# A change to a kernel

A Trainium2 kernel in Tile. Each change is traced through the code before it is run; then its result is given, and at the end why.

## The inputs

From the reference program:

~~~python
D_MODEL = 1024
BATCH = 1
SEQ = 256
DEPTH = 2
PLE_DIM = 256
DIFF_HEADS = 8
DIFF_HEAD_DIM = 64
DIFF_V_DIM = 2 * DIFF_HEAD_DIM
MLA_HEADS = 8
MLA_Q_RANK = 384
MLA_KV_RANK = 256
MLA_NOPE_DIM = 64
MLA_ROPE_DIM = 32
MLA_V_DIM = 64
ROPE_THETA = 10000.0
REL_BUCKETS = 32
REL_MAX_DIST = 128
DENSE_FF = 2816
N_EXPERTS = 8
TOP_K = 2
EXPERT_FF = 3584
EXPERT_BLOCK = 128
Q_BLOCK = 128
EPS = 1e-5
DEEPNORM_ALPHA = (2.0 * DEPTH) ** 0.25
DEEPNORM_BETA = (8.0 * DEPTH) ** -0.25
N_DENSE = (DEPTH + 1) // 2
N_MOE = DEPTH // 2
DIFF_Q_COLS = DIFF_HEADS * 2 * DIFF_HEAD_DIM
DIFF_K_COLS = DIFF_HEADS * 2 * DIFF_HEAD_DIM
DIFF_V_COLS = DIFF_HEADS * DIFF_V_DIM
GATE_COLS = 2 * D_MODEL
IN_SIZES = (DIFF_Q_COLS, DIFF_K_COLS, DIFF_V_COLS, MLA_Q_RANK, MLA_KV_RANK, MLA_ROPE_DIM, GATE_COLS)
IN_SPLIT_IDX = [sum(IN_SIZES[:j + 1]) for j in range(len(IN_SIZES) - 1)]
IN_COLS = sum(IN_SIZES)
D_FF = 2816
A_CHUNK = 128
A_GROUPS = 4
A_GROUP_DIM = 128
B_WINDOW = 128
C_HEADS = 4
def setup_inputs(seed=0):
    out = dict(first_inputs(seed))
    for name, value in second_inputs(seed + 1).items():
        if name != "x":
            out[name + "_2"] = value
    return out
def setup_inputs(seed=0):
    import zlib
    import numpy as np
    out = dict(_drawn_inputs(seed))
    spreads = {}
    factors = {'mla_kv_norm_g': 3.198, 'attn_sinks_2': 3.117, 'b_gate': 4.577}
    for name, (base, spread) in spreads.items():
        noise = np.random.default_rng([zlib.crc32(name.encode()), seed]).standard_normal(out[name].shape)
        drawn = base * np.exp(spread * noise) if base else spread * noise
        out[name] = __import__('jax').numpy.asarray(drawn.astype(out[name].dtype))
    for name, factor in factors.items():
        out[name] = (out[name] * factor).astype(out[name].dtype)
    return out
~~~

## The kernel

This version passes the check below. Parts that the changes do not touch are left out, as marked.

~~~python
import math
from contextlib import ExitStack, contextmanager
import numpy as np
import concourse.bacc as bacc
import concourse.bass as bass
import concourse.tile as tile
from concourse import mybir
from concourse.bass_utils import run_bass_kernel_spmd
F32 = mybir.dt.float32
F32R = mybir.dt.float32r
BF16 = mybir.dt.bfloat16
I32 = mybir.dt.int32
# ... lines 13 to 15 left out
P = 128
D = 1024
# ... lines 18 to 20 left out
SPLIT_BUFS = 6
LEAD = 2
# ... lines 23 to 33 stand in the diff
SB_EVERY = (2, 3)
SC_EVERY = 4
# ... lines 36 to 41 left out
LEAD_END = 5
LEAD_START = 5
# ... lines 44 to 50 stand in the diff
def host_constants():
    c = {}
# ... lines 53 to 64 left out
    half = 16
# ... lines 66 to 70 left out
    kk = np.arange(2 * P)
# ... lines 72 to 79 left out
    for off in (0, P):
        rows = []
# ... lines 82 to 98 left out
GAIN_AT = {}
# ... lines 100 to 110 left out
def small_operands(h):
# ... lines 112 to 119 left out
    by_key = pos.reshape(2, 4, 32).transpose(1, 0, 2).reshape(4, 64)
    si = np.concatenate([np.repeat(by_key, 32, 0), np.broadcast_to(pos, (P, 256)), pos.reshape(2, P).T], 1)
# ... lines 122 to 129 stand in the diff
        for ci, (a, b) in enumerate(chunks(n)):
            add((key, ci), name, idx, a, b)
    for i in range(2):
        for ci in range(6):
            add((i, "qkv", ci), "w_in", (i,), ci * 512, ci * 512 + 512)
        for ci in range(2):
# ... lines 136 to 138 left out
        full((i, "ukv"), "w_ukv", (i,), D)
        add((i, "ga", 1), "w_in", (i,), 4256, 4768)
        add((i, "gb", 0), "w_in", (i,), 4768, 5280)
        full((i, "bd"), "w_branch_diff", (i,), D)
        add((i, "gb", 1), "w_in", (i,), 5280, 5792)
        full((i, "bm"), "w_branch_mla", (i,), D)
        full((i, "wo"), "w_out", (i,), D)
        for ci in range(2):
            add((i, "pp", ci), "w_ple_proj", (i,), ci * 512, ci * 512 + 512)
        for ci in range(2):
            add((i, "pg", ci), "w_ple_gate", (i,), ci * 512, ci * 512 + 512)
        if i == 0:
            for ci, (a, b) in enumerate(chunks(2816)):
                add(("f1", ci), "dense_w1", (0,), a, b)
                add(("f3", ci), "dense_w3", (0,), a, b)
            full("f2", "dense_w2", (0,), D)
# ... lines 155 to 163 stand in the diff
            for ci, (a, b) in enumerate(chunks(2816)):
                add((l, tag, "a", ci), wi, (l,), a, b)
                add((l, tag, "b", ci), wi, (l,), 2816 + a, 2816 + b)
            full((l, tag, "o"), wo, (l,), D)
        ffn("F1", "ffn1_w_in_2", "ffn1_w_out_2")
        for key, a, b in (("au", 0, 512), ("av", 512, 1024), ("bq", 1024, 1536), ("bkv", 1536, 1792),
                          ("cq", 1792, 2304), ("ck", 2304, 2816), ("cv0", 2816, 3328), ("cv1", 3328, 3840),
                          ("cg0", 3840, 4352), ("cg1", 4352, 4864)):
            add((l, key), "w_in_2", (l,), a, b)
        for bi, br in enumerate(("a", "b", "c")):
# ... lines 174 to 176 left out
            full((l, "br" + br), "w_branch_%s_2" % br, (l,), D)
        full((l, "WO"), "w_out_2", (l,), D)
        ffn("F2", "ffn2_w_in_2", "ffn2_w_out_2")
    return out
def part_rows(n):
    return 2 if n > 256 else 4
# ... lines 183 to 189 stand in the diff
        g = []
        for k in range(0, kc, step):
            lk = min(step, kc - k)
# ... lines 193 to 209 stand in the diff
        self.loads = []
        self.splits = []
        self.index = {}
        self.next_load = 0
# ... lines 214 to 275 stand in the diff
            self.load()
# ... lines 277 to 294 stand in the diff
            hv = h[:, :sk * n].rearrange("p (k n) -> p k n", k=sk)
            lv = l[:, :sk * n].rearrange("p (k n) -> p k n", k=sk)
            i1 = nc.scalar.copy(hv, src)
            i2 = nc.vector.tensor_tensor(out=lv, in0=src, in1=hv.bitcast(F32), op=OP.subtract)
            if j == 0:
                m.tc.keep_in_program_order(i1)
            if self.pin:
                self.pin = False
                m.tc.keep_in_program_order(i2)
            self.ready[j] = (hv, lv)
            if last:
# ... lines 306 to 313 stand in the diff
        self.later = []
    def defer(self, fn, after=2):
        self.later.append([after, fn])
    def tick(self):
        for e in self.later:
            e[0] -= 1
        while self.later and self.later[0][0] <= 0:
            self.later.pop(0)[1]()
    def flush(self):
        while self.later:
            self.later.pop(0)[1]()
    def gemm(self, key, xT, hurry=False):
        m = self.m
        nc = m.nc
        ps = m.pmm.tile([P, 512], F32, name="mm", tag="mm")
        units = m.stream.index[key]
        for s in units:
            if hurry and s == units[-min(HURRY_AT, len(units))]:
                yield HURRY
            yield s
            li, kk, sk, k0, n, kc, last = m.stream.splits[s]
            wh, wl = m.stream.ready[s]
            for j in range(sk):
                k = k0 + j
# ... lines 338 to 341 left out
                nc.tensor.matmul(o, xl, wh[:, j, :], start=False, stop=(k == kc - 1))
            self.tick()
# ... lines 344 to 354 stand in the diff
                    m.nc.tensor.matmul(ps[c * 64:c * 64 + 64, :n], xT(k), w[:, c, j, :], start=(k == 0),
                                       stop=(k == kc - 1))
            m.stream.free(li)
            self.tick()
        return ps
def tview(groups):
    return lambda k: (groups[k // 4][:, 0, k % 4, :], groups[k // 4][:, 1, k % 4, :])
class Model:
    def __init__(self, tc, I, out, stop=None):
        self.tc = tc
        self.nc = tc.nc
        self.I = I
# ... lines 367 to 371 left out
    def after(self, *engines):
        with ExitStack() as cx:
            last = {}
# ... lines 375 to 391 left out
    def side(self, gen, every):
# ... lines 393 to 395 left out
    def side_tick(self):
        if not self.sides:
            return
        h = self.sides[0]
        h[2] += 1
        if h[2] >= h[1]:
            h[2] = 0
            self.side_step()
# ... lines 404 to 410 left out
    def drain(self, h):
        while h[0] is not None:
            self.side_step()
    def run_pair(self, g0, g1):
        S = self.stream
        def nxt(g):
# ... lines 417 to 420 left out
        cur = [nxt(g0), (BRK, 2)]
        gens = [g0, g1]
# ... lines 423 to 425 left out
        def step(i):
# ... lines 427 to 438 left out
        while cur[0] != DONE or cur[1] != DONE:
            d = pos[0] - pos[1]
            if cur[0] == HURRY:
                step(0)
            elif cur[1] == HURRY:
                step(1)
            elif isinstance(cur[1], tuple) and (d >= cur[1][1] or cur[0] == DONE or (cur[0] == BRK and d > 0)):
                step(1)
            elif isinstance(cur[0], int) and d < (cur[1][1] if isinstance(cur[1], tuple) else lead[0]):
                step(0)
            elif isinstance(cur[1], int) and d > 0:
                step(1)
            elif cur[0] == BRK and isinstance(cur[1], tuple):
                step(0)
            else:
                raise AssertionError((cur, pos))
# ... lines 455 to 463 stand in the diff
        return self.pst.tile(shape, dtype, name=name, tag="st")
    def kvt(self, shape, dtype=F32, name="kv"):
        return self.pkv.tile(shape, dtype, name=name, tag="kv")
    def sm(self, n, dtype=F32, name="sm"):
        return self.psm.tile([P, n], dtype, name=name, tag="sm")
    def aux(self, shape=(P, 512), name="aux"):
        return self.paux.tile(list(shape), F32, name=name, tag="aux")
    def bcast(self, row, n=D, name="bc"):
        t = self.A([P, n], F32, name=name) if n > 512 else self.st([P, n], F32, name=name)
        self.nc.gpsimd.dma_start(t, row.partition_broadcast(P))
        return t
# ... lines 475 to 482 left out
        for c1, c0 in ((-0.703952253, 0.703952253 * 2.38924456), (-0.50000012, 1.50000036)):
# ... lines 484 to 494 left out
    def meansq(self, st, n=1):
# ... lines 496 to 502 left out
    def T(self, src, k0, nk, gain=None, scale=None, dst=None):
        nc = self.nc
        tp = self.aux((P, 4, P), name="tp")
# ... lines 506 to 527 left out
    def Tplain(self, src, cols, width, dst, on_act):
        nc = self.nc
        tp = self.aux((P, 4, P), name="tp")
# ... lines 531 to 533 left out
        if on_act:
            nc.scalar.copy(dst, tp[:width, :n, :])
        else:
            nc.vector.tensor_copy(dst, tp[:width, :n, :])
    def staged(self, stages, n):
        for s in range(n + len(stages) - 1):
            for d in reversed(range(len(stages))):
                g = s - d
                if 0 <= g < n and stages[d] is not None:
                    stages[d](g)
            yield
    def plan(self):
# ... lines 546 to 568 stand in the diff
        self.c1 = c1
        self.ident = c1[:, :P]
# ... lines 571 to 574 left out
        nc.sync.dma_start(c1[:, :P], I["c1"][:, :P])
        self.X = []
        for t in range(2):
            x = self.A([P, D], F32, name="x0")
            for c in range(2 - t):
                w = D // (2 - t)
                nc.sync.dma_start(x[:, c * w:(c + 1) * w], I["x"][0, t * P:(t + 1) * P, c * w:(c + 1) * w])
# ... lines 582 to 592 left out
    def setup_side(self):
        nc, I = self.nc, self.I
        c1 = self.c1
# ... lines 596 to 603 left out
        for _ in range(SETUP_WAIT):
# ... lines 605 to 621 left out
        for i in range(2):
            r0, _ = GAIN_AT["diff_subln_g"]
# ... lines 624 to 634 left out
        for i in range(2):
            li = 0.8 - 0.6 * math.exp(-0.3 * i)
# ... lines 637 to 711 left out
        for kb, half in jobs:
# ... lines 713 to 732 left out
    def softmax_rows(self, s_ps, bias, rows, mx, sums, keys, init=None):
        nc = self.nc
        for ps, b, sb, c in rows:
# ... lines 736 to 739 left out
        nm = self.sm(n, name="nm")
        nc.vector.tensor_scalar(out=nm, in0=mx[:, :n], scalar1=-1.0, scalar2=None, op0=OP.mult)
        for ps, b, sb, c in rows:
            nc.scalar.activation(sb, sb, AF.Exp, bias=nm[:, c:c + 1], scale=1.0, accum_out=sums[:, c:c + 1])
        return nm
    def diff_attention(self, t, i, qT, kTs, vs, o):
        nc = self.nc
        nk = t + 1
        G = 4 // nk
        n = 8 // G
        keys = nk * P
        st = [{} for _ in range(n)]
# ... lines 752 to 761 left out
        def soft(g):
# ... lines 763 to 766 left out
            rows = [(d["s"][m][:, hh, :], self.bias[t](g * G + hh), d["a"][m][:, hh, :], m * G + hh)
# ... lines 768 to 786 left out
                    nc.tensor.transpose(d["tp"][:, hh * nk + kb, :], d["a"][0][:, hh, kb * P:(kb + 1) * P], self.ident)
# ... lines 788 to 819 left out
    def plain_attention(self, t, score_mm, bias, v_of, oT, nh, banks, init=None, sink=None):
        nc = self.nc
        nk = t + 1
        per = 4 // nk
        G = per * banks
        n = nh // G
        keys = nk * P
        st = [{} for _ in range(n)]
# ... lines 828 to 834 left out
        def soft(g):
# ... lines 836 to 839 left out
            rows = []
# ... lines 841 to 843 left out
            nm = self.softmax_rows(None, None, rows, mx, d["sum"], keys,
# ... lines 845 to 868 left out
                        nc.tensor.transpose(d["tp"][b][:, j * nk + kb, :], d["a"][b][:, j, kb * P:(kb + 1) * P],
                                            self.ident)
# ... lines 871 to 887 left out
        def out(g):
            d = st[g]
            n = per // 2
            for b in range(banks):
                k0 = (b * (nh // banks) + g * per) // 2
# ... lines 893 to 896 left out
    def layernorm(self, z, st, g, b, stats=None):
# ... lines 898 to 918 left out
    def ln_T(self, th, x, piece, gain=None):
        xg = [self.A([P, 2, 4, P], F32R, name="tg"), None]
        with self.tc.high_priority(offset=EV_PRIO):
# ... lines 922 to 931 left out
        if key not in self.sh:
# ... lines 933 to 949 left out
    def thread1(self, t):
        nc, I = self.nc, self.I
        th = Thread(self)
# ... lines 953 to 959 left out
        for i in range(2):
# ... lines 961 to 978 left out
            if t == 0 and i == 0:
                self.drain(self.t5)
# ... lines 981 to 1040 left out
            def toa(c):
                self.drain(da)
# ... lines 1043 to 1066 left out
            def tob():
                self.drain(ma[0])
# ... lines 1069 to 1152 left out
    def ffn_up(self, th, ka, kb, xT, rstd, n=2816):
        nc = self.nc
        hg = []
        for ci, c0 in enumerate(range(0, n, 512)):
# ... lines 1157 to 1174 left out
        ps = self.aux(name="lgp")
# ... lines 1176 to 1195 left out
    def routing(self):
        nc = self.nc
        lg = self.lg
        rank = self.pc.tile([P, 2, 8], F32, name="rank")
# ... lines 1200 to 1216 left out
        ps = self.aux(name="posp")
# ... lines 1218 to 1235 left out
        self.eid = self.pc.tile([P, 8], I32, name="eid")
        nc.vector.tensor_copy(self.eid, er)
# ... lines 1238 to 1246 stand in the diff
        nc.vector.tensor_scalar(out=g[:, 0:2], in0=ex, scalar1=1.0, scalar2=None, op0=OP.add)
        nc.vector.reciprocal(g[:, 0:2], g[:, 0:2])
# ... lines 1249 to 1264 left out
        nc.vector.tensor_scalar(out=cr[:, :BIG], in0=cr[:, :BIG], scalar1=-64.0, scalar2=None, op0=OP.add)
        cm = self.sm(1, name="cm")
        nc.vector.tensor_reduce(out=cm, in_=cr, axis=AX.X, op=OP.max)
# ... lines 1268 to 1281 stand in the diff
        for t in range(2):
# ... lines 1283 to 1289 stand in the diff
                for j in range(4):
                    k = c * 4 + j
                    for t in range(2):
                        nc.tensor.matmul(p[:, j, :], self.XM[t][:, k * P:(k + 1) * P], s[:, t, :], start=(t == 0),
                                         stop=(t == 1))
                gp.append(p)
                yield
                if c == 0:
                    nc.scalar.copy(sT, tp[:, 0:2, :])
            for p in gp:
                d = self.A([P, 2, 4, P], F32R, name="xe")
                nc.scalar.copy(d[:, 0], p)
                nc.vector.tensor_tensor(out=d[:, 1], in0=p, in1=d[:, 0].bitcast(F32), op=OP.subtract)
                xg.append(d)
        else:
            yield
            nc.scalar.copy(sT, tp[:, 0:2, :])
            tf = self.token_of_slot(tp)
            ti = self.sm(1, I32, name="toki")
            nc.vector.tensor_copy(ti, tf)
            rows = self.A([P, D], F32, name="rows")
            nc.gpsimd.indirect_dma_start(out=rows, out_offset=None, in_=self.xrows[:, :],
                                         in_offset=bass.IndirectOffsetOnAxis(ap=ti[:, 0:1], axis=0))
            for _ in range(GATHER_WAIT):
                yield
            for c in range(2):
                xg.append(self.A([P, 2, 4, P], F32R, name="xe"))
                self.T(rows, 4 * c, 4, dst=xg[c])
                yield
        self.EX[r] = (xg, sT)
    def token_of_slot(self, tp):
        nc = self.nc
        w = self.st([P, 2, P], name="tokw")
        for t in range(2):
            nc.vector.scalar_tensor_tensor(out=w[:, t, :], in0=self.iota, scalar=float(t * P), in1=tp[:, t, :],
                                           op0=OP.add, op1=OP.mult)
        tf = self.sm(1, name="tokf")
        nc.vector.tensor_reduce(out=tf, in_=w.rearrange("p t n -> p (t n)"), axis=AX.X, op=OP.add)
# ... lines 1328 to 1334 stand in the diff
        tp = self.aux((P, 4, P), name="ohp")
        for t in range(2):
# ... lines 1337 to 1347 stand in the diff
        rows = self.st([P, 512], F32, name="rows")
        nc.gpsimd.indirect_dma_start(out=rows, out_offset=None,
                                     in_=self.xrows[:, :].rearrange("t (h n) -> (t h) n", h=2),
                                     in_offset=bass.IndirectOffsetOnAxis(ap=ti[:, 0:1], axis=0))
        for _ in range(GATHER_WAIT):
            yield
        x = self.A([P, 4, 2, 64], F32, name="xs")
        self.Tplain(rows, [rows[:, j * P:(j + 1) * P] for j in range(4)], P, x.rearrange("p j h n -> p j (h n)"), True)
# ... lines 1356 to 1371 stand in the diff
        nc = self.nc
# ... lines 1373 to 1379 stand in the diff
        nc = self.nc
        xg, sT = self.EX.pop(r)
        xT = tview(xg)
        hg = []
        side = None
        for ci in range(7):
            ps = yield from th.gemm((r, "e1", ci), xT)
            sl = self.st([P, 512], name="sl")
            nc.scalar.activation(sl, ps, AF.Silu)
            ps = yield from th.gemm((r, "e3", ci), xT)
            h = self.st([P, 512], name="h")
            nc.vector.tensor_tensor(out=h, in0=sl, in1=ps, op=OP.mult)
            hg.append(None)
            def tr(ci=ci, h=h, hg=hg):
                hg[ci] = self.T(h, 0, 4)
            th.defer(tr, 2)
            if ci == GATHER_AT and nxt is not None:
                side = self.gather_side(nxt)
        for ci in range(2):
            ps = yield from th.gemm((r, "e2", ci), lambda k: tview(hg)(k))
            y = self.A([P, 2, 512], F32R, name="y")
            nc.scalar.copy(y[:, 0, :], ps)
            nc.vector.tensor_tensor(out=y[:, 1, :], in0=ps, in1=y[:, 0, :].bitcast(F32), op=OP.subtract)
            def scatter(t, ci=ci, y=y):
                p = self.aux(name="scp")
                nc.tensor.matmul(p, sT[:, t, :], y[:, 0, :], start=True, stop=False)
                nc.tensor.matmul(p, sT[:, t, :], y[:, 1, :], start=False, stop=True)
                self.add_rows(t, ci * 512, ci * 512 + 512, p, r)
            th.defer(lambda f=scatter: f(0), 2)
# ... lines 1409 to 1422 stand in the diff
                if ci == 6:
                    nc.gpsimd.memset(h[64:P, :], 0.0)
                if ci % 4 == 0:
                    hT.append(self.A([P, 2, 4, 2, 64], F32, name="hT"))
            sl = self.st([P, 512], name="sl")
            nc.scalar.activation(sl[64:P, :], ps[0:64, :], AF.Silu)
            nc.vector.tensor_tensor(out=h[odd * 64:odd * 64 + 64, :], in0=sl[64:P, :], in1=ps[64:P, :], op=OP.mult)
            if odd or ci == 6:
                def tr(h=h, d=hT[-1], j=ci // 2 % 2):
                    self.Tplain(h, [h[:, q * P:(q + 1) * P] for q in range(4)], P,
# ... lines 1433 to 1439 stand in the diff
        ps = yield from th.gemm_pair((r, 7), hk)
        y = self.A([P, 2, 512], F32R, name="y")
        nc.scalar.copy(y[:, 0, :], ps)
# ... lines 1443 to 1455 stand in the diff
        tb = self.st([P, 6], F32, name="otab")
        ot = self.st([P, 3, 2, 8], name="ovt")
        s = self.kvt([P, 2, P], name="oh2")
        xg = [self.A([P, 4, P], name="oxe") for _ in range(2)]
        sT = self.A([P, 2, P], name="osT")
        hT = [self.A([P, 8, P], name="ohT") for _ in range(4)]
        wr = [self.A([P, 4, 256], name="owr") for _ in range(3)]
# ... lines 1463 to 1470 stand in the diff
            nc.vector.tensor_tensor(out=ot[:, 0], in0=ot[:, 0], in1=off[:, None, :].to_broadcast([P, 2, 8]), op=OP.add)
# ... lines 1472 to 1474 left out
            with tc.For_i(0, 8, 1) as e:
                nc.sync.dma_start(tb, self.dtab[bass.ds(e, 1)].rearrange("a p n -> (a p) n"))
                self.onehot(s, self.iota, lambda t: tb[:, t:t + 1], lambda t: tb[:, 2 + t:3 + t])
                for c in range(2):
                    p = self.aux((P, 4, P), name="gp")
# ... lines 1480 to 1486 stand in the diff
                def prod(w, rows, c0, lhs):
                    ps = self.pmm.tile([P, 512], F32, name="mm", tag="mm")
                    n = rows // P
                    for k in range(0, n, 4):
                        r = wr[turn[0] % 3]
                        turn[0] += 1
                        v = I[w].rearrange("(e g p k n) -> e g p k n", e=8, p=P, k=4, n=512)
                        g = c0 // 512 * (n // 4) + k // 4
                        nc.sync.dma_start(r, v[bass.ds(e, 1), g, :, :, c0 % 512:c0 % 512 + 256].rearrange(
# ... lines 1496 to 1500 left out
                for ci in range(14):
                    p1 = prod("expert_w1", D, ci * 256, lambda k: xg[k // 4][:, k % 4, :])
                    nc.scalar.activation(sl, p1[:, :256], AF.Silu)
                    p3 = prod("expert_w3", D, ci * 256, lambda k: xg[k // 4][:, k % 4, :])
# ... lines 1505 to 1507 left out
                for ci in range(4):
                    ps = prod("expert_w2", 3584, ci * 256, lambda k: hT[k // 8][:, k % 8, :])
                    nc.scalar.copy(y, ps[:, :256])
                    for t in range(2):
                        p = self.aux(name="scp")
                        nc.tensor.matmul(p[:, :256], sT[:, t, :], y, start=True, stop=True)
# ... lines 1514 to 1519 stand in the diff
        al = []
        for c in range(2):
            a = self.A([P, 4, 256], F32, name="alibi")
            self.tc.keep_in_program_order(nc.sync.dma_start(a, I["alibi"][:, c * 4:c * 4 + 4, :]))
            al.append(a)
        self.alibi = lambda h: al[h // 4][:, h % 4, :]
        self.decay = self.A([P, 2, 4, P], F32, name="decay")
        self.tc.keep_in_program_order(nc.sync.dma_start(self.decay, I["decay"]))
    def rms_stats(self, x, cols=D):
# ... lines 1529 to 1546 left out
    def thread2(self, t):
        nc, I = self.nc, self.I
        th = Thread(self)
# ... lines 1550 to 1558 left out
        def residual(key, hg, scale, nxt, hurry=False):
# ... lines 1560 to 1575 left out
        for l in range(2):
# ... lines 1577 to 1612 left out
            def start_swa():
                self.Tplain(bk, [bk[:, 0, :]], P, bkT, True)
                per = 4 // (t + 1)
# ... lines 1616 to 1623 left out
                sk = lay["sink"]
# ... lines 1625 to 1639 left out
            for c in range(2):
                ps = yield from th.gemm((l, "cv%d" % c), xT)
                nc.scalar.activation(cv[:, 2 * c:2 * c + 2, :].rearrange("p h e -> p (h e)"), ps, AF.Copy,
                                     scale=rs[:, 0:1])
# ... lines 1644 to 1655 left out
            for bi, br in enumerate("abc"):
# ... lines 1657 to 1665 left out
                if br == "a":
                    self.drain(sa)
                    yg = [self.T(ya, 0, 4, scale=0.5)]
                elif br == "b":
                    self.drain(sb[0])
                    yg = [ybT]
                else:
                    self.drain(sc)
# ... lines 1674 to 1701 left out
    def layer2_consts(self, l):
        nc, I = self.nc, self.I
# ... lines 1704 to 1717 left out
        for _ in range(3):
# ... lines 1719 to 1724 left out
        tp = self.aux(name="bstp")
# ... lines 1726 to 1739 left out
        ps = self.aux((P, 4, P), name="gmp")
# ... lines 1741 to 1789 left out
    def build(self, stop=None):
        tc = self.tc
        nc = self.nc
        with ExitStack() as cx:
# ... lines 1794 to 1803 left out
            self.pmm = pool("mm", 3, space=bass.MemoryType.PSUM)
            self.paux = pool("aux", 5, space=bass.MemoryType.PSUM)
            self.pd = pool("dram", 1, space=bass.MemoryType.DRAM)
# ... lines 1807 to 1811 left out
            self.XM, self.XA, self.EX = [None, None], [None, None], {}
            self.lg = self.pc.tile([P, 2, 8], F32, name="lgt")
            self.dtab = self.pd.tile([8, P, 6], F32, name="dtab")
            self.xrows = self.pd.tile([2 * P, D], F32, name="xrows")
# ... lines 1816 to 1822 stand in the diff
_INS = ["x", "p", "positions", "rel_bias_table", "w_in", "b_gate", "lambda_q1", "lambda_k1", "lambda_q2", "lambda_k2",
        "diff_subln_g", "mla_q_norm_g", "w_uq", "mla_kv_norm_g", "w_ukv", "w_branch_diff", "w_branch_mla", "w_out",
        "ln_mix_g", "ln_mix_b", "dense_w1", "dense_w3", "dense_w2", "router_w", "expert_w1", "expert_w3", "expert_w2",
        "w_ple_gate", "w_ple_proj", "ln_ffn_g", "ln_ffn_b", "ffn1_norm_2", "ffn1_w_in_2", "ffn1_w_out_2",
# ... lines 1827 to 1829 left out
def build(inputs):
# ... lines 1831 to 1833 left out
    SHAPES.update({n: a.shape for n, a in host.items()})
# ... lines 1835 to 1848 left out
~~~

## The check

Each version is built for the chip and then run in the instruction-level simulator with its race detector on. The run must end, and the outputs must be finite and agree with the reference within bounds. A version can fail by a data race, a semaphore race, a deadlock, NaN or inf, wrong values, a read of memory that it has not written, or a refusal by the build. The simulator fills memory that was never written with NaN and refuses most reads of bytes that still belong to an earlier tile. Tile gives a tile its slot at its first write; tiles of one tag take their slots in the order in which the code first writes them, while other ready work may be reordered; a deadlock over slots is found when the kernel is built.

## Change 1, to the kernel above

~~~diff
--- before.py
+++ after.py
@@ -23,11 +23,8 @@
 SLOTS = 23
 KV_BUFS = 4
 STAGES = 8
-SM_N = 2
-SM_END = 7
 TOA = 3
 TOB = 3
-SMALL_AT = 1
 EV_PRIO = 100
 DA_EVERY = (2, 2)
 SA_EVERY = 2
@@ -44,7 +41,9 @@
 HURRY_AT = 3
 AHEAD = 5
 BIG = 5
-ORDER = (0, 5, 1, 6, 2, 7, 3, 4)
+SMALL_FROM = 12
+SMALL_TO = 20
+SPLIT_LEAD = 2.5
 BRK = "brk"
 HURRY = "hurry"
 DONE = "done"
@@ -122,8 +121,8 @@
     return {"sf": np.ascontiguousarray(sf), "si": np.ascontiguousarray(si)}
 def weight_plan():
     out = []
-    def add(key, name, idx, c0, c1, small=0):
-        out.append((key, name, idx, c0, c1, small))
+    def add(key, name, idx, c0, c1):
+        out.append((key, name, idx, c0, c1))
     def chunks(n):
         return [(c, min(c + 512, n)) for c in range(0, n, 512)]
     def full(key, name, idx, n):
@@ -155,9 +154,8 @@
         else:
             for e in range(8):
                 for ci in range(7):
-                    small = [SM_N if SMALL_AT <= 7 * e + ci < SM_END else 0 for j in range(2)]
-                    add((e, "e1", ci), "expert_w1", (0, e), ci * 512, ci * 512 + 512, small[0])
-                    add((e, "e3", ci), "expert_w3", (0, e), ci * 512, ci * 512 + 512, small[1])
+                    add((e, "e1", ci), "expert_w1", (0, e), ci * 512, ci * 512 + 512)
+                    add((e, "e3", ci), "expert_w3", (0, e), ci * 512, ci * 512 + 512)
                 full((e, "e2"), "expert_w2", (0, e), D)
     for l in range(2):
         def ffn(tag, wi, wo):
@@ -183,7 +181,7 @@
 def weight_groups(shapes):
     out = []
     end = {}
-    for key, name, idx, c0, c1, small in weight_plan():
+    for key, name, idx, c0, c1 in weight_plan():
         kc = shapes[name][-2] // P
         n = c1 - c0
         step = 2 * part_rows(n)
@@ -193,17 +191,32 @@
             at = end.get(name, 0)
             g.append((at, k, lk))
             end[name] = at + P * lk * n
-        out.append((key, name, idx, c0, n, kc, small, g))
+        out.append((key, name, idx, c0, n, kc, g))
     return out, end
 def packed_weights(h):
     plan, end = weight_groups({n: a.shape for n, a in h.items()})
     packs = {n: np.empty(m, h[n].dtype) for n, m in end.items()}
-    for key, name, idx, c0, n, kc, small, groups in plan:
+    for key, name, idx, c0, n, kc, groups in plan:
         w = h[name][idx]
         for at, k, lk in groups:
             dst = packs[name][at:at + P * lk * n].reshape(P, lk, n)
             dst[:] = w[k * P:(k + lk) * P, c0:c0 + n].reshape(lk, P, n).transpose(1, 0, 2)
     return packs
+def chunk_loads(name, n, kc, groups):
+    out = []
+    per = part_rows(n)
+    for at, k, rows in groups:
+        units = [(kk, min(per, rows - kk), k + kk, n, kc, kk + per >= rows) for kk in range(0, rows, per)]
+        out.append(([(name, at, rows, 0, rows, n)], units))
+    return out
+def pair_loads(chunks):
+    out = []
+    kc = chunks[0][2]
+    for g, (_, k, rows) in enumerate(chunks[0][3]):
+        for j in range(0, rows, 2):
+            out.append(([(name, gr[g][0], rows, j, 2, n) for name, n, _, gr in chunks],
+                        [(None, 2, k + j, 512, kc, True)]))
+    return out
 class Stream:
     def __init__(self, m):
         self.m = m
@@ -214,62 +227,66 @@
         self.next_split = 0
         self.next_use = 0
         self.owed = 0
+        self.hold = None
         self.pin = True
         self.raw = {}
         self.ready = {}
-    def add(self, key, name, n, kc, small, groups, rank=None):
-        per = part_rows(n)
-        lst = []
-        for at, k, rows in groups:
-            lk = per if len(lst) < small else rows
-            for j in range(0, rows, lk):
-                li = len(self.loads)
-                self.loads.append(([(name, at, rows, j, lk, n)], lk < rows, rank))
-                kk = 0
-                while kk < lk:
-                    sk = min(per, lk - kk)
-                    lst.append(len(self.splits))
-                    self.splits.append((li, kk, sk, k + j + kk, n, kc, kk + sk == lk))
-                    kk += sk
+    def unit(self, key, li, kk, sk, k0, n, kc, last):
+        self.index.setdefault(key, []).append(len(self.splits))
+        self.splits.append((li, kk, sk, k0, n, kc, last))
+    def add(self, key, name, n, kc, groups):
         assert key not in self.index
-        self.index[key] = lst
-    def add_pair(self, key, chunks, kc, rank):
-        lst = []
-        for g in range(len(chunks[0][2])):
-            k, rows = chunks[0][2][g][1:]
-            for j in range(0, rows, 2):
-                li = len(self.loads)
-                self.loads.append(([(name, gr[g][0], rows, j, 2, n) for name, n, gr in chunks], False, rank))
-                lst.append(len(self.splits))
-                self.splits.append((li, None, 2, k + j, 512, kc, True))
-        assert key not in self.index
-        self.index[key] = lst
+        for pieces, units in chunk_loads(name, n, kc, groups):
+            self.loads.append((pieces, None))
+            for u in units:
+                self.unit(key, len(self.loads) - 1, *u)
+    def add_experts(self, one):
+        big, small = [], []
+        for r in range(8):
+            if r < BIG:
+                for k, (name, n, kc, groups) in one.items():
+                    big += [((r,) + k, r, pieces, units) for pieces, units in chunk_loads(name, n, kc, groups)]
+            else:
+                for ci in range(8):
+                    ab = [one["e1", ci], one["e3", ci]] if ci < 7 else [one["e2", 0], one["e2", 1]]
+                    small += [((r, ci), r, pieces, units) for pieces, units in pair_loads(ab)]
+        step = (len(big) - SMALL_FROM - SMALL_TO) / len(small)
+        work, load = [], []
+        for i, x in enumerate(big):
+            load.append((i - SPLIT_LEAD, x))
+            work += [(i + j / len(x[3]), x, u) for j, u in enumerate(x[3])]
+        for i, x in enumerate(small):
+            load.append((SMALL_FROM + i * step, x))
+            work += [(SMALL_FROM + i * step, x, u) for u in x[3]]
+        li = {}
+        for _, x in sorted(load, key=lambda a: a[0]):
+            li[id(x)] = len(self.loads)
+            self.loads.append((x[2], x[1]))
+        self.hold = len(self.splits) + 1
+        for _, x, u in sorted(work, key=lambda a: a[0]):
+            self.unit(x[0], li[id(x)], *u)
     def load(self, parts=1):
-        while self.next_load < len(self.loads):
-            li = self.next_load
-            pieces, small, rank = self.loads[li]
-            if rank is not None and rank not in self.m.expert:
-                self.owed += 1
-                return
-            self.next_load += 1
-            if small:
-                r = self.m.A([P, 1024], F32, name="raws")
+        if self.next_load == len(self.loads):
+            return
+        li = self.next_load
+        pieces, rank = self.loads[li]
+        if rank is not None and rank not in self.m.expert:
+            self.owed += 1
+            return
+        self.next_load += 1
+        r = self.m.praw.tile([P, 2048], F32, name="raw", tag="raw")
+        for i, (name, at, rows, j0, lk, n) in enumerate(pieces):
+            v = r[:, i * lk * n:(i + 1) * lk * n].rearrange("p (k n) -> p k n", k=lk)
+            if rank is None:
+                src = self.m.I[name][at:at + P * rows * n].rearrange("(p k n) -> p k n", p=P, k=rows)
             else:
-                r = self.m.praw.tile([P, 2048], F32, name="raw", tag="raw")
-            for i, (name, at, rows, j0, lk, n) in enumerate(pieces):
-                v = r[:, i * lk * n:(i + 1) * lk * n].rearrange("p (k n) -> p k n", k=lk)
-                if rank is None:
-                    src = self.m.I[name][at:at + P * rows * n].rearrange("(p k n) -> p k n", p=P, k=rows)
-                else:
-                    w = self.m.I[name].rearrange("(e q) -> e q", e=8)
-                    src = w[bass.ds(self.m.expert[rank], 1), at:at + P * rows * n].rearrange(
-                        "a (p k n) -> p (a k) n", p=P, k=rows)
-                q = lk // parts
-                for j in range(0, lk, q):
-                    self.m.nc.sync.dma_start(v[:, j:j + q], src[:, j0 + j:j0 + j + q])
-            self.raw[li] = r if len(pieces) > 1 else v
-            if not small:
-                return
+                w = self.m.I[name].rearrange("(e q) -> e q", e=8)
+                src = w[bass.ds(self.m.expert[rank], 1), at:at + P * rows * n].rearrange(
+                    "a (p k n) -> p (a k) n", p=P, k=rows)
+            q = lk // parts
+            for j in range(0, lk, q):
+                self.m.nc.sync.dma_start(v[:, j:j + q], src[:, j0 + j:j0 + j + q])
+        self.raw[li] = r if len(pieces) > 1 else v
     def pay(self):
         n, self.owed = self.owed, 0
         for _ in range(n):
@@ -277,18 +294,23 @@
     def start(self):
         for _ in range(RAW_BUFS - 1):
             self.load()
+    def ahead(self, j, n):
+        while n and j + 1 < len(self.splits):
+            j += 1
+            n -= self.splits[j][1] is not None
+        return j
     def need(self, idx):
         m = self.m
         nc = m.nc
         while self.next_split <= min(idx, len(self.splits) - 1):
             j = self.next_split
             li, kk, sk, k0, n, kc, last = self.splits[j]
-            if li not in self.raw:
+            if kk is None:
+                self.next_split += 1
+                continue
+            if li not in self.raw or j == self.hold:
                 return
             self.next_split += 1
-            if kk is None:
-                self.ready[j] = self.raw[li].rearrange("p (c k n) -> p c k n", c=2, k=sk)
-                continue
             src = self.raw[li][:, kk:kk + sk, :]
             h = m.pw.tile([P, 1024], F32R, name="wh", tag="wh")
             l = m.pw.tile([P, 1024], F32R, name="wl", tag="wl")
@@ -306,8 +328,7 @@
                 self.free(li)
     def free(self, li):
         del self.raw[li]
-        if not self.loads[li][1]:
-            self.load()
+        self.load()
 class Thread:
     def __init__(self, m):
         self.m = m
@@ -344,11 +365,11 @@
         return ps
     def gemm_pair(self, key, xT):
         m = self.m
-        ps = m.pmm.tile([P, 512], F32, name="mm", tag="mm")
+        ps = m.aux(name="pair")
         for s in m.stream.index[key]:
             yield s
             li, _, sk, k0, n, kc, _ = m.stream.splits[s]
-            w = m.stream.ready.pop(s)
+            w = m.stream.raw[li].rearrange("p (c k n) -> p c k n", c=2, k=sk)
             for j in range(sk):
                 k = k0 + j
                 for c in range(2):
@@ -455,9 +476,17 @@
     def run_one(self, g):
         for s in g:
             if isinstance(s, int):
-                self.stream.need(s + SPLIT_BUFS - 2)
+                self.stream.need(self.stream.ahead(s, SPLIT_BUFS - 2))
                 self.stream.next_use = s + 1
                 self.side_tick()
+    def run_merged(self, gens):
+        cur = [next(g, None) for g in gens]
+        while any(c is not None for c in cur):
+            i = min((c, i) for i, c in enumerate(cur) if c is not None)[1]
+            self.stream.need(self.stream.ahead(cur[i], SPLIT_BUFS - 2))
+            self.stream.next_use = cur[i] + 1
+            self.side_tick()
+            cur[i] = next(gens[i], None)
     def A(self, shape, dtype=F32, name="a"):
         return self.pa.tile(shape, dtype, name=name, tag="A")
     def st(self, shape, dtype=F32, name="st"):
@@ -546,23 +575,13 @@
         S = self.stream = Stream(self)
         self.expert = {}
         one = {}
-        for key, name, idx, c0, n, kc, small, groups in weight_groups(SHAPES)[0]:
+        for key, name, idx, c0, n, kc, groups in weight_groups(SHAPES)[0]:
             if not name.startswith("expert_"):
-                S.add(key, name, n, kc, small, groups)
-                continue
-            if idx[1] > 0:
-                continue
-            one[key[1:] if key[1] in ("e1", "e3") else ("e2", key[1])] = (name, n, kc, small, groups)
-            if ("e2", 1) not in one:
-                continue
-            for i, r in enumerate(ORDER):
-                if r < BIG:
-                    for k, (nm, nn, kk, sm, gr) in one.items():
-                        S.add((r,) + k, nm, nn, kk, sm if i == 0 else 0, gr, r)
-                else:
-                    for ci in range(8):
-                        ab = [one["e1", ci], one["e3", ci]] if ci < 7 else [one["e2", 0], one["e2", 1]]
-                        S.add_pair((r, ci), [(nm, nn, gr) for nm, nn, _, _, gr in ab], ab[0][2], r)
+                S.add(key, name, n, kc, groups)
+            elif idx[1] == 0:
+                one[key[1:] if key[1] in ("e1", "e3") else ("e2", key[1])] = (name, n, kc, groups)
+                if ("e2", 1) in one:
+                    S.add_experts(one)
     def setup(self):
         nc, I = self.nc, self.I
         c1 = self.pc.tile([P, C1_W], F32, name="c1")
@@ -1238,9 +1257,11 @@
         def reg(r):
             self.expert[r] = nc.values_load(self.eid[0:1, r:r + 1], engines=[mybir.EngineType.SP], min_val=0,
                                             max_val=7)
-        reg(ORDER[0])
+        reg(0)
         self.stream.pay()
-        for r in ORDER[1:]:
+        for r in range(BIG, 8):
+            reg(r)
+        for r in range(1, BIG):
             reg(r)
         yield
         g = self.sm(4, name="gw")
@@ -1268,14 +1289,15 @@
         self.cmax = self.pc.tile([P, 1], I32, name="cmax")
         nc.vector.tensor_copy(self.cmax, cm)
         yield
-        yield from self.gather(ORDER[0])
+        yield from self.gather(0)
+        self.stream.hold = None
     def onehot(self, s, io, pos, sel):
         for t in range(2):
             self.nc.vector.tensor_scalar(out=s[:, t, :], in0=io, scalar1=pos(t), scalar2=sel(t), op0=OP.is_equal,
                                          op1=OP.mult)
     def gather(self, r):
         nc = self.nc
-        s = self.kvt([P, 2, P], name="oh")
+        s = self.st([P, 2, P], name="oh")
         self.onehot(s, self.iota, lambda t: self.rtab[:, 0, t, r:r + 1], lambda t: self.rtab[:, 1, t, r:r + 1])
         yield
         tp = self.aux((P, 4, P), name="ohp")
@@ -1283,7 +1305,7 @@
             nc.tensor.transpose(tp[:, t, :], s[:, t, :], self.ident)
         sT = self.kvt([P, 2, P], F32R, name="ohT")
         xg = []
-        if r == ORDER[0]:
+        if r == 0:
             gp = []
             for c in range(2):
                 p = self.aux((P, 4, P), name="gp")
@@ -1328,7 +1350,7 @@
         return tf
     def gather64(self, r):
         nc = self.nc
-        s = self.kvt([P, 2, 2, 64], name="oh")
+        s = self.st([P, 2, 2, 64], name="oh")
         io = self.iota[:, None, :64].to_broadcast([P, 2, 64])
         self.onehot(s, io, lambda t: self.rtab[:, 0, t, r:r + 1], lambda t: self.rtab[:, 1, t, r:r + 1])
         yield
@@ -1337,11 +1359,9 @@
             nc.tensor.transpose(tp[:, t, :], s[:, t].rearrange("p h n -> p (h n)"), self.ident)
         yield
         half = (self.upper[:, 64:65], self.tril[:, 64:65])
-        sT = []
+        sT = self.kvt([P, 2, 2, P], F32R, name="ohT")
         for h in range(2):
-            d = self.kvt([P, 2, P], F32R, name="ohT")
-            nc.scalar.activation(d, tp[:, 0:2, :], AF.Copy, scale=half[h])
-            sT.append(d)
+            nc.scalar.activation(sT[:, h], tp[:, 0:2, :], AF.Copy, scale=half[h])
         tf = self.token_of_slot(tp)
         ti = self.sm(1, I32, name="toki")
         nc.vector.tensor_scalar(out=ti, in0=tf, scalar1=2.0, scalar2=half[1], op0=OP.mult, op1=OP.add)
@@ -1356,16 +1376,25 @@
         yield
         self.EX[r] = (x, sT)
     def moe(self):
-        nc, I = self.nc, self.I
-        th = Thread(self)
         self.drain(self.route)
         self.xbs = self.pc.tile([P, 2, 4, 6], F32, name="xbs")
+        self.gathers = {BIG: self.gather_side(BIG)}
+        self.run_merged([self.larger(), self.smaller()])
         self.overflow()
-        self.lnf = [self.bcast(I["ln_ffn_g"][1]), self.bcast(I["ln_ffn_b"][1])]
-        for i, r in enumerate(ORDER):
-            nxt = ORDER[i + 1] if i < 7 else None
-            yield from (self.expert128 if r < BIG else self.expert64)(th, r, nxt)
+    def larger(self):
+        th = Thread(self)
+        for r in range(BIG):
+            if r == BIG - 1:
+                I = self.I
+                self.lnf = [self.bcast(I["ln_ffn_g"][1]), self.bcast(I["ln_ffn_b"][1])]
+            yield from self.expert128(th, r, r + 1 if r + 1 < BIG else None)
         th.flush()
+    def smaller(self):
+        th = Thread(self)
+        for r in range(BIG, 8):
+            yield from self.expert64(th, r, r + 1 if r < 7 else None)
+        th.flush()
+        self.small_done = True
     def gather_side(self, r):
         return self.side(self.gather(r) if r < BIG else self.gather64(r), GA_EVERY)
     def add_rows(self, t, a, b, p, r):
@@ -1373,7 +1402,8 @@
         z = self.XA[t][:, a:b]
         nc.vector.scalar_tensor_tensor(out=z, in0=p, scalar=self.rtab[:, 2, t, r:r + 1], in1=z, op0=OP.mult,
                                        op1=OP.add)
-        if r == ORDER[-1]:
+        if r == BIG - 1:
+            assert self.small_done
             for c in range(a // 256, b // 256):
                 nc.vector.bn_stats(self.xbs[:, t, c, :], self.XA[t][:, c * 256:(c + 1) * 256])
     def expert128(self, th, r, nxt):
@@ -1409,14 +1439,16 @@
             th.defer(lambda f=scatter: f(1), 3)
         if side is not None:
             self.drain(side)
+    def slots64(self, r):
+        if r not in self.EX:
+            self.drain(self.gathers[r])
+        return self.EX[r]
     def expert64(self, th, r, nxt):
         nc = self.nc
-        x, sT = self.EX.pop(r)
         hT = []
         h = None
-        side = None
         for ci in range(7):
-            ps = yield from th.gemm_pair((r, ci), lambda k: x[:, k % 4, k // 4, :])
+            ps = yield from th.gemm_pair((r, ci), lambda k: self.slots64(r)[0][:, k % 4, k // 4, :])
             odd = ci % 2
             if not odd:
                 h = self.st([P, 512], name="h")
@@ -1433,7 +1465,7 @@
                                 d[:, j].rearrange("p q c n -> p q (c n)"), True)
                 th.defer(tr, 1)
             if ci == GATHER_AT64 and nxt is not None:
-                side = self.gather_side(nxt)
+                self.gathers[nxt] = self.gather_side(nxt)
         def hk(k):
             ci, q = k // 4, k % 4
             return hT[ci // 4][:, ci // 2 % 2, q, ci % 2, :]
@@ -1443,13 +1475,12 @@
         nc.vector.tensor_tensor(out=y[:, 1, :], in0=ps, in1=y[:, 0, :].bitcast(F32), op=OP.subtract)
         def scatter(c, t):
             p = self.aux(name="scp")
-            nc.tensor.matmul(p, sT[c][:, t, :], y[:, 0, :], start=True, stop=False)
-            nc.tensor.matmul(p, sT[c][:, t, :], y[:, 1, :], start=False, stop=True)
+            sT = self.EX[r][1]
+            nc.tensor.matmul(p, sT[:, c, t, :], y[:, 0, :], start=True, stop=False)
+            nc.tensor.matmul(p, sT[:, c, t, :], y[:, 1, :], start=False, stop=True)
             self.add_rows(t, c * 512, c * 512 + 512, p, r)
         for n, (c, t) in enumerate(((0, 0), (0, 1), (1, 0), (1, 1))):
-            th.defer(lambda c=c, t=t: scatter(c, t), 2 + n)
-        if side is not None:
-            self.drain(side)
+            th.defer(lambda c=c, t=t: scatter(c, t), 1 + n // 2)
     def overflow(self):
         nc, tc, I = self.nc, self.tc, self.I
         cnt = nc.values_load(self.cmax[0:1, 0:1], min_val=0, max_val=256)
@@ -1463,8 +1494,11 @@
         sl = self.st([P, 256], name="sl")
         h = self.st([P, 256], name="h")
         y = self.st([P, 256], name="oy")
+        rows = [self.A([P, D], F32, name="orows") for _ in range(2)]
         turn = [0]
         with tc.If(cnt > 64):
+            for t in range(2):
+                nc.sync.dma_start(rows[t], self.xrows[t * P:(t + 1) * P, :])
             off = self.sm(8, name="off")
             nc.vector.tensor_scalar(out=off, in0=self.erank, scalar1=float(BIG), scalar2=64.0, op0=OP.is_ge, op1=OP.mult)
             nc.vector.tensor_copy(ot, self.tab)
@@ -1480,7 +1514,7 @@
                     for j in range(4):
                         k = c * 4 + j
                         for t in range(2):
-                            nc.tensor.matmul(p[:, j, :], self.XM[t][:, k * P:(k + 1) * P], s[:, t, :],
+                            nc.tensor.matmul(p[:, j, :], rows[t][:, k * P:(k + 1) * P], s[:, t, :],
                                              start=(t == 0), stop=(t == 1))
                     nc.scalar.copy(xg[c], p)
                 self.Tplain(s, [s[:, t, :] for t in range(2)], P, sT, True)
@@ -1514,6 +1548,9 @@
                         z = self.XA[t][:, ci * 256:(ci + 1) * 256]
                         nc.vector.scalar_tensor_tensor(out=z, in0=p[:, :256], scalar=tb[:, 4 + t:5 + t], in1=z,
                                                        op0=OP.mult, op1=OP.add)
+            for t in range(2):
+                for c in range(4):
+                    nc.vector.bn_stats(self.xbs[:, t, c, :], self.XA[t][:, c * 256:(c + 1) * 256])
     def setup2(self):
         I = self.I
         nc = self.nc
@@ -1816,7 +1853,7 @@
             self.plan()
             self.setup()
             self.run_pair(self.thread1(0), self.thread1(1))
-            self.run_one(self.moe())
+            self.moe()
             self.stream.pin = True
             self.run_pair(self.thread2(0), self.thread2(1))
 SHAPES = {}
~~~

### Trace

1. Hunks in order.
- Constants: `SM_N`, `SM_END`, `SMALL_AT` and `ORDER` go; `SMALL_FROM`, `SMALL_TO` and `SPLIT_LEAD` come.
- Weight plan: the `small` field goes. `chunk_loads` and `pair_loads` build load lists.
- Stream: `add_experts` sorts loads and units; `hold`, `ahead` and a single-tag `load` (tag "raw") are new. The "raws" tiles of tag "A" go.
- `gemm_pair`: PSUM moves from tag "mm" (3) to "aux" (5), and weights come from `stream.raw`.
- `run_merged` interleaves `larger()` and `smaller()`; overflow moves after both.
- Registers are read in the order 0, 5 to 7, 1 to 4.
- One-hots move from "kv" to "st"; the two `ohT` tiles of `gather64` become one [P,2,2,P].
- `slots64` drains gathers late; scatter defers become 1,1,2,2; `add_rows` asserts `small_done`.
- Overflow reads `rows` loaded from `xrows`, and `bn_stats` is repeated inside the If.

2. Are keys and tuples consistent? Expert e1 keys are `(e,"e1",ci)`, so `key[1:]` is ("e1",ci). `full((e,"e2"))` gives ((e,"e2"),ci), stored as ("e2",ci). Big keys become (r,"e1",ci) or (r,"e2",ci), as `gemm` asks; small keys are (r,ci), as `gemm_pair` asks. `idx[1] == 0` and `("e2", 1) in one` are both true once only, so `add_experts` runs once. The pair unit (None,2,k+j,512,kc,True) fits `unit(key, li, kk, sk, k0, n, kc, last)`.

3. Counts. e1 and e3 have kc=8, n=512, per=2 and groups of 4 rows: 2 loads per chunk, 28 per expert. e2 has kc=28: 7 loads per chunk, 14. That is 42 per expert, 210 big loads, each with 2 units. Small: 7 chunks times 4 pair loads plus 14 is 42, so 126. The step is (210-12-20)/126 = 1.4127. The first small unit is at 12, a middle one (63) at 101, the last at 188.6.

4. Can `assert self.small_done` fail and stop the build? Expert 4 covers positions 168 to 210; its e2 starts at 196, and its first scatter follows position 203. `run_merged` picks the smaller split index, so the last small unit at 188.6 is consumed first. The same `next` runs on through `th.flush()` and `self.small_done = True`. The assertion holds.

5. Is a raw tile present when used? Big load i sorts at i-2.5 and its units at i and i+0.5. `ahead` with 4 skips pair units, so big units about two positions ahead are split. At small position p, loads sorted earlier are bigs below p+2.5 and smaller pairs. Pairs below p are freed after use; bigs up to about p+1.5 are freed by splitting. One or two unfreed loads stand before the pair. First trip: bigs 0 to 14 precede small 0, and at position 12 all but the last one or two are split. Middle and end have the same spacing. For big i, preceding pairs lie below i-2.5, already consumed when it is split near i-2. A window of three or four loads suffices; `RAW_BUFS` is left out, so its value cannot be checked.

6. Could `hold` freeze the splitter? It is base+1, taken before the units are appended. It stops the splitter at that second unit until route executes `self.stream.hold = None`. `moe` first runs `self.drain(self.route)`, before `run_merged`. While held, `need` returns and thread1 needs only indices below base. The hold is lifted in time.

7. Are registers present at the load? `load` returns with `owed` when a rank is missing. `reg(0)` then `pay()` issues owed loads; the first fifteen are rank 0. All ranks are registered before the next yield. After `moe` no expert load remains, so overflow's `cnt` has less register pressure than before.

8. Is the pair weight view sound? With two pieces, `raw[li]` is the whole [P,2048] tile; each piece fills lk*n=1024 elements, and "(c k n)" with c=2, k=2 gives n=512. `free(li)` follows the matmuls in code, and the slot's next DMA waits on readers through Tile. Skipping pairs in `need` touches nothing.

9. PSUM. The pair tile occupies an aux bank for 4 units, or 14 for the last product. Column halves 0:64 and 64:128 are different quadrants, and the Trainium skill's PSUM page limits a start matmul's clear to the quadrants written, so neither half clears the other. Of five aux banks, one goes to the pair and one may be held by `ohp` over a yield; three remain for transposes and scatters. Gather 0, with `ohp` and two `gp`, finishes before any pair opens. The pair's first write comes after `slots64` returns, since arguments are evaluated first, so no bank is held while waiting for its own gather.

10. Can draining inside a matmul argument re-enter a generator? Sides hold gather generators only, and `larger` and `smaller` are not sides. `gathers[6]` and `gathers[7]` are set at `GATHER_AT64` of the preceding expert. A queued gather for `larger` may be stepped first, harmlessly.

11. KV slots, `KV_BUFS = 4`. `larger` holds `ohT` for r and r+1; `smaller` holds one for each of two experts, since the two halves are now one tile. The total is four. Old small scatters run by the second tick of the next expert, old big ones by the third, before the next gather. The budget is exactly full, without a cycle. The new tile is 2 KiB per partition; other kv sizes are largely left out.

12. A slots, 23. Late in a big expert's up phase: XA 2, current slots 2, next slots 2 plus `rows` 1, `hg` 7, making 14. The small side: x, two hT, next x and y, about 5. That is 19; `lnf` adds 2 only at r=4, when no next slots exist. Setup2 tiles would add 3, though its call place is not printed. Overflow: 2+1+4+3+2=12, plus XA and lnf, 16. No excess is visible. The line that makes the "st" pool is unprinted; held there are, among others, h, sl, the small h and `rows`, each with forward readers.

13. Does late overflow lose data? Its XA additions follow all experts and commute with theirs. Stats made at r=4 would be stale, but the If branch ends with `bn_stats` over t 0..1 and c 0..3, filling all of [P,2,4,6]. When cnt is at most 64 the earlier stats stand. The rows come from `xrows`, which both gathers already use as XM's token rows; its writer is left out, but Tile tracks the DRAM read. Both matmul operands are F32.

14. Half-scatter: `sT[:, c, t, :]` is [P,P] F32R against F32R y. `activation(sT[:, h], ...)` reads PSUM [P,2,P] with the same scale columns, which is legal for ScalarE. `EX[r]` is not popped, so the deferred scatter finds it.

15. Weighing. No certain fault is met. The remaining risk is slot deadlock in "A", "kv" or "st", whose competing demand is partly unprinted, and the raw window. The riskiest new access is `m.stream.raw[li]` in `gemm_pair`, closed by `load.append((i - SPLIT_LEAD, x))` with `ahead`. The forecast is a pass.

Verdict before the run: it passes the check (chance of passing: 77 in 100).

### Result

The version passed the check. It also gave the right result on a Trainium2 chip.

## Why change 1 passed

A near version deadlocked:

~~~text
DeadlockException: Deadlock detected!
Tile oh_8450 (needed by I-8451, InstTensorScalarPtr from kernel.py::1296) is waiting for a slot of tag 'kv' of pool 'kv' (bufs=4); all of that tag's slots are held by ohT_7485, ohT_7627, ohT_7629, ohT_8061.
Tile raw_8752 (needed by I-8753, InstDMACopy from kernel.py::288) is waiting for a slot of tag 'raw' (without tag= or offset=, a tile's tag is its name) of pool 'raw' (bufs=4); all of that tag's slots are held by raw_8614, raw_8647, raw_8686, raw_8745.
If the tiles on a line above must be live at the same time, raise bufs= for their tag or give some of them another tag.
  line 1885, in kernel: nc, arrays = build(inputs)
[cut]
~~~

From that version to this one:

~~~diff
--- before.py
+++ after.py
@@ -1298,5 +1298,5 @@
     def gather(self, r):
         nc = self.nc
-        s = self.kvt([P, 2, P], name="oh")
+        s = self.st([P, 2, P], name="oh")
         self.onehot(s, self.iota, lambda t: self.rtab[:, 0, t, r:r + 1], lambda t: self.rtab[:, 1, t, r:r + 1])
         yield
@@ -1351,5 +1351,5 @@
     def gather64(self, r):
         nc = self.nc
-        s = self.kvt([P, 2, 2, 64], name="oh")
+        s = self.st([P, 2, 2, 64], name="oh")
         io = self.iota[:, None, :64].to_broadcast([P, 2, 64])
         self.onehot(s, io, lambda t: self.rtab[:, 0, t, r:r + 1], lambda t: self.rtab[:, 1, t, r:r + 1])
@@ -1360,9 +1360,7 @@
         yield
         half = (self.upper[:, 64:65], self.tril[:, 64:65])
-        sT = []
+        sT = self.kvt([P, 2, 2, P], F32R, name="ohT")
         for h in range(2):
-            d = self.kvt([P, 2, P], F32R, name="ohT")
-            nc.scalar.activation(d, tp[:, 0:2, :], AF.Copy, scale=half[h])
-            sT.append(d)
+            nc.scalar.activation(sT[:, h], tp[:, 0:2, :], AF.Copy, scale=half[h])
         tf = self.token_of_slot(tp)
         ti = self.sm(1, I32, name="toki")
@@ -1479,6 +1477,6 @@
             p = self.aux(name="scp")
             sT = self.EX[r][1]
-            nc.tensor.matmul(p, sT[c][:, t, :], y[:, 0, :], start=True, stop=False)
-            nc.tensor.matmul(p, sT[c][:, t, :], y[:, 1, :], start=False, stop=True)
+            nc.tensor.matmul(p, sT[:, c, t, :], y[:, 0, :], start=True, stop=False)
+            nc.tensor.matmul(p, sT[:, c, t, :], y[:, 1, :], start=False, stop=True)
             self.add_rows(t, c * 512, c * 512 + 512, p, r)
         for n, (c, t) in enumerate(((0, 0), (0, 1), (1, 0), (1, 1))):
~~~

The easiest place to break was tag "kv", with `KV_BUFS = 4`. `self.run_merged([self.larger(), self.smaller()])` keeps two expert chains alive at once. Each can hold `ohT` for its current and its next expert, because the deferred scatters still read `sT`.

The passing version needs one `ohT` per expert: two for `larger` and two for `smaller`, exactly four. `sT = self.kvt([P, 2, 2, P], F32R, name="ohT")` keeps both halves in one slot, and `s = self.st(...)` takes the one-hot out of the tag.

In the near version `gather64` took two `ohT` slots, so the two chains could want 2 + 4 = 6, and `oh` took slots of the same tag too. Its message shows this: `oh_8450` waits while four `ohT` tiles hold every slot. `ohT_7627` and `ohT_7629` are likely the two halves of one small expert, and `ohT_7485` and `ohT_8061` likely belong to two larger ones. The wait for `raw_8752` is likely a consequence: loads back up behind work that cannot go on.

The deciding rule comes from the message: tiles live together need enough `bufs` for their tag, or another tag. The near version was stopped while building, so nothing of it reached a chip. The passing version's chip result was right.

The trace in hindsight. The forecast was right. Step 11 decided it: two plus two `ohT` tiles against four slots, with the old scatters run within a few ticks. Step 12 lists "st" tiles but omits `tokw`, and also `oh`, which alone of the two the change moved there; the pass settles that "st" holds them. Step 5 lacked `RAW_BUFS`; the near message prints `bufs=4` for 'raw', and the pass shows that the order of loads fits. Steps 10 and 12 rested on left-out lines (the side queue, and the sizes and counts of pools), and the pass settles that no slot deadlock arises there. The result alone does not show whether the overflow branch of step 13 was taken with these inputs.

To carry over. When two generator chains that share a tag are merged, count per chain the tiles held by the current step, the prefetched step and the deferred readers, and compare the sum with `bufs`, including short-lived tiles such as `oh` of the same tag.
